# A change to a kernel

A Trainium2 kernel in Tile. Each change is traced through the code before it is run; then its result is given, and at the end why.

## The inputs

From the reference program:

~~~python
D_MODEL = 1024
BATCH = 1
SEQ = 2048
DEPTH = 1
PLE_DIM = 256
MLA_HEADS = 4
QK_NOPE_DIM = 128
QK_ROPE_DIM = 64
QK_HEAD_DIM = QK_NOPE_DIM + QK_ROPE_DIM
V_HEAD_DIM = 128
Q_LORA_RANK = 256
KV_LORA_RANK = 128
ROPE_THETA = 10000.0
MLA_WIDTH = MLA_HEADS * V_HEAD_DIM
Q_BLOCK = 128
MLSTM_HEADS = 4
MLSTM_HEAD_DIM = 128
MLSTM_WIDTH = MLSTM_HEADS * MLSTM_HEAD_DIM
CONV_WIDTH = 4
CHUNK = 64
D_MIX = MLA_WIDTH + MLSTM_WIDTH
IN_SIZES = (Q_LORA_RANK, KV_LORA_RANK, QK_ROPE_DIM, MLSTM_WIDTH, MLSTM_WIDTH, MLSTM_WIDTH, MLSTM_WIDTH, MLSTM_HEADS, MLSTM_HEADS)
D_IN = sum(IN_SIZES)
D_FF = ((8 * D_MODEL + 3 * 256 - 1) // (3 * 256)) * 256
EPS = 1e-6
kernel_name = "hymba_mla_mlstm_layer"
_drawn_inputs = setup_inputs
def setup_inputs(seed: int = 0) -> dict:
    key = jax.random.key(seed)
    ks = jax.random.split(key, 26)
    f32 = jnp.float32
    def nrm(k, shape, scale):
        return jax.random.normal(k, shape, f32) * scale
    def gain(k, shape):
        return 1.0 + 0.05 * jax.random.normal(k, shape, f32)
    L = DEPTH
    x = nrm(ks[0], (BATCH, SEQ, D_MODEL), 1.0)
    p = nrm(ks[1], (DEPTH, BATCH, SEQ, PLE_DIM), 1.0)
    offset = jax.random.randint(ks[2], (BATCH, 1), 0, 1024, dtype=jnp.int32)
    positions = (offset + jnp.arange(SEQ, dtype=jnp.int32)[None, :]).astype(jnp.int32)
    return {
        "x": x,
        "p": p,
        "positions": positions,
        "attn_pre_norm": gain(ks[3], (L, D_MODEL)),
        "attn_post_norm": gain(ks[4], (L, D_MODEL)),
        "w_in": nrm(ks[5], (L, D_MODEL, D_IN), D_MODEL ** -0.5),
        "q_norm": gain(ks[6], (L, Q_LORA_RANK)),
        "kv_norm": gain(ks[7], (L, KV_LORA_RANK)),
        "w_uq": nrm(ks[8], (L, Q_LORA_RANK, MLA_HEADS * QK_HEAD_DIM), Q_LORA_RANK ** -0.5),
        "w_ukv": nrm(ks[9], (L, KV_LORA_RANK, MLA_HEADS * (QK_NOPE_DIM + V_HEAD_DIM)), KV_LORA_RANK ** -0.5),
        "conv_w": nrm(ks[10], (L, CONV_WIDTH, 2 * MLSTM_WIDTH), CONV_WIDTH ** -0.5),
        "conv_b": nrm(ks[11], (L, 2 * MLSTM_WIDTH), 0.02),
        "gate_bias_i": nrm(ks[12], (L, MLSTM_HEADS), 0.1),
        "gate_bias_f": 3.0 + nrm(ks[13], (L, MLSTM_HEADS), 0.5),
        "mlstm_norm": gain(ks[14], (L, MLSTM_WIDTH)),
        "w_out": nrm(ks[15], (L, D_MIX, D_MODEL), D_MIX ** -0.5),
        "ffn_pre_norm": gain(ks[16], (L, D_MODEL)),
        "ffn_post_norm": gain(ks[17], (L, D_MODEL)),
        "w_gate": nrm(ks[18], (L, D_MODEL, D_FF), D_MODEL ** -0.5),
        "w_up": nrm(ks[19], (L, D_MODEL, D_FF), D_MODEL ** -0.5),
        "w_down": nrm(ks[20], (L, D_FF, D_MODEL), D_FF ** -0.5),
        "w_ple_proj": nrm(ks[21], (L, PLE_DIM, D_MODEL), PLE_DIM ** -0.5),
        "w_ple_gate": nrm(ks[22], (L, D_MODEL, D_MODEL), D_MODEL ** -0.5),
    }
def setup_inputs(seed=0):
    import zlib
    import numpy as np
    out = dict(_drawn_inputs(seed))
    spreads = {}
    factors = {'q_norm': 7.204,
     'kv_norm': 4.168,
     'conv_b': 28.607,
     'gate_bias_i': 200.0,
     'gate_bias_f': 30.832,
     'mlstm_norm': 8.0}
    for name, (base, spread) in spreads.items():
        noise = np.random.default_rng([zlib.crc32(name.encode()), seed]).standard_normal(out[name].shape)
        drawn = base * np.exp(spread * noise) if base else spread * noise
        out[name] = __import__('jax').numpy.asarray(drawn.astype(out[name].dtype))
    for name, factor in factors.items():
        out[name] = (out[name] * factor).astype(out[name].dtype)
    return out
~~~

## The kernel

This version passes the check below. Parts that the changes do not touch are left out, as marked.

~~~python
import math
from contextlib import ExitStack
import concourse.bass as bass
import concourse.tile as tile
from concourse import mybir
F32 = mybir.dt.float32
F32R = mybir.dt.float32r
I32 = mybir.dt.int32
AF = mybir.ActivationFunctionType
ALU = mybir.AluOpType
AX = mybir.AxisListType
PSUM = bass.MemoryType.PSUM
DRAM = bass.MemoryType.DRAM
P = 128
D = 1024
T = 2048
TB = 512
NB = T // TB
KD = D // P
DFF = 2816
KF = DFF // P
PLE = 256
H = 4
EPS = 1e-6
QK_SCALE = 192.0 ** -0.5
DH_SCALE = 128.0 ** -0.5
NEG = -1e30
MAGIC_RSQRT = float(0x5F3759DF)
MAGIC_ROUND = 12582912.0
def two_pi_parts():
    import numpy as np
    from fractions import Fraction
    pi = Fraction("3.14159265358979323846264338327950288419716939937510582097494459")
    rest, parts = 2 * pi, []
    for _ in range(6):
        e = math.floor(math.log2(float(rest)))
        step = Fraction(2) ** (e - 10)
        part = (rest // step) * step
        parts.append(float(part))
        rest -= part
    return parts
class Layer:
    def __init__(self, ctx, tc, a):
        self.ctx, self.tc, self.nc, self.a = ctx, tc, tc.nc, a
        self.later = []
    def pool(self, stack, name, bufs=1, space=None):
        kw = {} if space is None else {"space": space}
        return stack.enter_context(self.tc.tile_pool(name=name, bufs=bufs, **kw))
    def setup(self):
# ... lines 50 to 52 left out
        def const(name, shape):
            t = c.tile(shape, F32, name=name)
            nc.scalar.dma_start(out=t, in_=a[name])
            return t
# ... lines 57 to 60 left out
        self.ones = c.tile([P, P], F32, name="ones")
        nc.vector.memset(self.ones, 1.0)
        R = H * T // P
        self.cols = c.tile([P, 3, R], F32, name="g_cols")
        self.dec = c.tile([P, R], F32, name="g_dec")
        self.rmean = {}
        for n in (1024, 256, 128):
            self.rmean[n] = c.tile([P, 1], F32, name=f"rmean{n}")
            nc.vector.memset(self.rmean[n], 1.0 / n)
        dt = self.dram.tile
        self.lat_raw = [dt([3, P, TB], F32, name=f"lat_raw{b}") for b in range(NB)]
        self.lat = [dt([3, P, TB], F32, name=f"lat{b}") for b in range(NB)]
        self.kg = dt([72, T], F32, name="kg")
        self.qk = [dt([8, P, 2 * TB], F32, name=f"qk{i}") for i in range(2)]
        self.vT = [dt([H, P, 2 * TB], F32, name=f"vT{i}") for i in range(2)]
        self.so = [dt([H, P, 2 * TB], F32, name=f"so{i}") for i in range(2)]
        self.q_n = [dt([H, P, TB], F32, name=f"q_n{b}") for b in range(NB)]
        self.k_n = [dt([H, P, TB], F32, name=f"k_n{b}") for b in range(NB)]
        self.v_n = [dt([4, P, H * P], F32, name=f"v_n{b}") for b in range(NB)]
        self.q_r = [dt([2, P, TB], F32, name=f"q_r{b}") for b in range(NB)]
        self.k_r = [dt([64, TB], F32, name=f"k_r{b}") for b in range(NB)]
        self.mix = [dt([2 * H, P, TB], F32, name=f"mix{b}") for b in range(NB)]
        self.y1 = [dt([KD, P, TB], F32, name=f"y1_{b}") for b in range(NB)]
        self.h1 = [dt([KD, P, TB], F32, name=f"h1_{b}") for b in range(NB)]
        self.hf = [dt([KF, P, TB], F32, name=f"hf{b}") for b in range(NB)]
        self.y2 = [dt([KD, P, TB], F32, name=f"y2_{b}") for b in range(NB)]
        self.pj = [dt([KD, P, TB], F32, name=f"pj{b}") for b in range(NB)]
        self.f = [dt([KD, P, TB], F32, name=f"f{b}") for b in range(NB)]
        self.u = [dt([KD, P, TB], F32, name=f"u{b}") for b in range(2)]
        self.h2 = [dt([KD, P, TB], F32, name=f"h2_{b}") for b in range(NB)]
    def tt(self, eng, out, x, y, op):
        (self.nc.gpsimd if eng == "pool" else self.nc.vector).tensor_tensor(out=out, in0=x, in1=y, op=op)
    def split(self, src, hi, lo, hi_eng="act", lo_eng="dve"):
        if hi_eng == "act":
            self.nc.scalar.copy(out=hi, in_=src)
        else:
            self.nc.vector.tensor_copy(out=hi, in_=src)
        self.tt(lo_eng, lo, src, hi.bitcast(F32), ALU.subtract)
    def mm3(self, out, w, x, start, stop):
        mm = self.nc.tensor.matmul
        mm(out, w[0], x[0], start=start, stop=False)
        mm(out, w[0], x[1], start=False, stop=False)
        mm(out, w[1], x[0], start=False, stop=stop)
    def rsqrt(self, pool, name, m, shape):
        v = self.nc.vector
        y = pool.tile(shape, F32, name=name + "_y", bufs=2)
        b = pool.tile(shape, F32, name=name + "_b", bufs=2)
        v.tensor_scalar(y.bitcast(I32), m.bitcast(I32), -0.5, MAGIC_RSQRT, ALU.mult, ALU.add)
        for _ in range(3):
            v.tensor_tensor(b, y, y, ALU.mult)
            v.scalar_tensor_tensor(b, b, -0.5, m, ALU.mult, ALU.mult)
            v.scalar_tensor_tensor(y, b, 1.5, y, ALU.add, ALU.mult)
        return y
    def rms_begin(self, pool, acc, n, name="nrm"):
        nc = self.nc
        st = self.aux()
        for j in range(4):
            nc.tensor.matmul(st[:, j:j + 1], acc[:, j * P:(j + 1) * P], self.rmean[n], start=True, stop=True)
        m = pool.tile([P, 4], F32, name=name + "_m", bufs=2)
        nc.vector.tensor_scalar(m, st[:, 0:4], EPS, None, ALU.add)
        return self.rsqrt(pool, name, m, [P, 4])
    def rms_end(self, pool, y):
        nc = self.nc
        rb = self.aux()
        for j in range(4):
            dg = pool.tile([P, P], F32, name="nrm_dg", bufs=1)
            nc.vector.tensor_scalar(dg, self.ident, y[:, j:j + 1], None, ALU.mult)
            nc.tensor.matmul(rb[:, j * P:(j + 1) * P], self.ones, dg, start=True, stop=True)
        r = pool.tile([P, TB], F32, name="nrm_r", bufs=2)
        nc.scalar.copy(out=r, in_=rb)
        return r
    def rms_later(self, acc, n, then):
        def begin():
            y = self.rms_begin(self.g, acc, n)
            self.later.append(lambda: then(self.rms_end(self.g, y)))
        self.later.append(begin)
    def run_later(self):
        todo, self.later = self.later, []
        for f in todo:
            f()
    def bank(self):
        return self.ps.tile([P, TB], F32, name="ps")
    def aux(self):
        return self.psx.tile([P, TB], F32, name="psx")
    def square_sum(self, acc, src, first, eng="pool"):
        nc, g = self.nc, self.g
        if first:
            nc.scalar.activation(out=acc, in_=src, func=AF.Square)
            return
        sq = g.tile([P, TB], F32, name="sq", bufs=self.sq_bufs)
        nc.scalar.activation(out=sq, in_=src, func=AF.Square)
        self.tt(eng, acc, acc, sq, ALU.add)
    def acc_tile(self):
        return self.g.tile([P, TB], F32, name="acc", bufs=self.acc_bufs)
    def load(self, src):
        t = self.g.tile([P, TB], F32, name="ld", bufs=self.ld_bufs)
        self.nc.sync.dma_start(out=t, in_=src)
        return t
    def x_pair(self, src, lo_eng="dve"):
        g = self.g
        hi = g.tile([P, TB], F32R, name="xh", bufs=28)
        lo = g.tile([P, TB], F32R, name="xl", bufs=28)
        self.split(src, hi, lo, "act", lo_eng)
        return hi, lo
    def w_pair(self, src, n=TB, lo_eng="dve"):
        g = self.g
        hi = g.tile([P, TB], F32R, name="wh", bufs=self.w_bufs)
        lo = g.tile([P, TB], F32R, name="wl", bufs=self.w_bufs)
        self.split(src[:, :n], hi[:, :n], lo[:, :n], "act", lo_eng)
        return hi, lo
    def w_load(self, src, n=TB):
        t = self.g.tile([P, TB], F32, name="wr", bufs=self.wr_bufs)
        self.nc.sync.dma_start(out=t[:, :n], in_=src)
        return t
    def x_ops(self, get):
        g, tt = self.g, self.tt
        ops = [[] for _ in range(7)]
        for kk in range(4):
            b11, b12 = get(kk, 0), get(kk, 1)
            b21, b22 = get(4 + kk, 0), get(4 + kk, 1)
            t1 = g.tile([P, TB], F32, name="tt", bufs=2)
            t2 = g.tile([P, TB], F32, name="tt", bufs=2)
            ops[0].append(self.x_pair(b11, "pool"))
            tt("dve", t1, b12, b11, ALU.subtract)
            tt("dve", t2, b22, t1, ALU.subtract)
            ops[1].append(self.x_pair(t2, "pool"))
            ops[2].append(self.x_pair(b21, "pool"))
            tt("dve", b12, b22, b12, ALU.subtract)
            ops[3].append(self.x_pair(b12, "dve"))
            ops[4].append(self.x_pair(t1, "pool"))
            tt("dve", b21, t2, b21, ALU.subtract)
            ops[5].append(self.x_pair(b21, "dve"))
            ops[6].append(self.x_pair(b22, "pool"))
        return ops
    def w_ops(self, w1, w2):
        g, tt = self.g, self.tt
        a11, a12 = self.w_load(w1[:, 0:512]), self.w_load(w1[:, 512:1024])
        a21, a22 = self.w_load(w2[:, 0:512]), self.w_load(w2[:, 512:1024])
        def tmp():
            return g.tile([P, TB], F32, name="st", bufs=2)
        s1, s2 = tmp(), tmp()
        tt("pool", s1, a21, a22, ALU.add)
        o0 = self.w_pair(a11, lo_eng="pool")
        tt("dve", s2, s1, a11, ALU.subtract)
        o1 = self.w_pair(s2)
        o2 = self.w_pair(a12, lo_eng="pool")
        tt("pool", a21, a11, a21, ALU.subtract)
        o3 = self.w_pair(a21)
        o4 = self.w_pair(s1)
        o5 = self.w_pair(a22, lo_eng="pool")
        tt("dve", a12, a12, s2, ALU.subtract)
        o6 = self.w_pair(a12)
        return [o0, o1, o2, o3, o4, o5, o6]
    def strassen(self, xo, pairs, emit):
        nc, g, tt = self.nc, self.g, self.tt
        def ct():
            return g.tile([P, TB], F32, name="ct", bufs=self.ct_bufs)
        def prod(ps, w, x, kk, start, stop):
            s = slice(kk * P, (kk + 1) * P)
            self.mm3(ps, (w[0][:, s], w[1][:, s]), x[kk], start, stop)
        n = len(pairs)
        for j, (w1, w2) in enumerate(pairs):
            wo = self.w_ops(w1, w2)
            ps = [self.bank() for _ in range(7)]
            if j in (0, n - 1):
                for kk in range(4):
                    for i in range(7):
                        prod(ps[i], wo[i], xo[i], kk, kk == 0, kk == 3)
            else:
                for i in range(7):
                    for kk in range(4):
                        prod(ps[i], wo[i], xo[i], kk, kk == 0, kk == 3)
            self.run_later()
            p1, p6, p2, p7, p5, p4, p3 = ps
            c1, u2, c2, u3, c5, c22 = (ct() for _ in range(6))
            nc.scalar.copy(out=c1, in_=p1)
            tt("dve", u2, p6, c1, ALU.add)
            nc.scalar.copy(out=c2, in_=p2)
            tt("pool", c1, c2, c1, ALU.add)
            emit(j, 0, 0, c1)
            tt("dve", u3, p7, u2, ALU.add)
            nc.scalar.copy(out=c5, in_=p5)
            tt("dve", c22, p5, u3, ALU.add)
            emit(j, 1, 1, c22)
            tt("dve", u3, u3, p4, ALU.subtract)
            emit(j, 1, 0, u3)
            tt("pool", u2, c5, u2, ALU.add)
            tt("dve", u2, p3, u2, ALU.add)
            emit(j, 0, 1, u2)
    def phase1(self):
        nc, a, V = self.nc, self.a, self.vecs
        st = ExitStack()
        with st:
            g = self.g = self.pool(st, "inp")
            self.ps = self.pool(st, "ps", bufs=7, space=PSUM)
            self.psx = self.pool(st, "psx", bufs=1, space=PSUM)
            self.ld_bufs, self.w_bufs, self.ct_bufs = 5, 7, 8
            self.wr_bufs, self.acc_bufs, self.sq_bufs = 5, 2, 1
            halo = None
            rs, xo = {}, {}
            def x_src(k, b):
                return a["xT"][k, :, b * TB:(b + 1) * TB]
            def stats(t, get):
                acc = self.acc_tile()
                for k in range(KD):
                    self.square_sum(acc, get(k, t), k == 0, "pool" if k % 2 else "dve")
                return acc
            def next_u(t, r):
                for k in range(KD):
                    x = self.load(x_src(k, 2 + t))
                    nc.vector.scalar_tensor_tensor(x, x, V[:, k:k + 1], r, ALU.mult, ALU.mult)
                    nc.sync.dma_start(out=self.u[t][k], in_=x)
            def next_stats(t):
                acc = stats(t, lambda k, t: self.load(x_src(k, 2 + t)))
                self.rms_later(acc, 1024, lambda r: next_u(t, r))
            def ops(get):
                def unit(k, t):
                    x = get(k, t)
                    nc.vector.scalar_tensor_tensor(x, x, V[:, k:k + 1], rs[t], ALU.mult, ALU.mult)
                    return x
                return self.x_ops(unit)
            pw = [self.w_pair(self.w_load(a["w_ple_proj"][:, i * 512:(i + 1) * 512])) for i in range(4)]
            self.embed_proj(0, pw)
            first = {}
            def keep(k, t):
                if (k, t) not in first:
                    if k == 7:
                        x = g.tile([P, TB], F32, name="ld", bufs=self.ld_bufs)
                    else:
                        x = g.tile([P, TB], F32, name="xh" if k % 4 < 2 else "xl", bufs=28)
                    nc.sync.dma_start(out=x, in_=x_src(k, t))
                    first[k, t] = x
                return first[k, t]
            for k in (0, 4, 1, 5, 2, 6, 3, 7):
                for t in range(2):
                    keep(k, t)
            for t in range(2):
                rs[t] = self.rms_end(g, self.rms_begin(g, stats(t, keep), 1024))
            for b in range(1, NB):
                self.embed_proj(b, pw)
            xo = ops(keep)
            halo = self.project(0, xo, None, next_stats)
            self.rope_tables()
            self.up_proj(0)
            xo = self.x_ops(lambda k, t: self.load(self.u[t][k]))
            self.project(1, xo, halo, None)
            self.up_proj(1)
    def up_proj(self, tb):
        nc, a, g = self.nc, self.a, self.g
        lat = [[self.x_pair(self.load(self.lat[2 * tb + t][i]), "pool") for i in range(3)] for t in range(2)]
        def put(ps, dst):
            c = g.tile([P, TB], F32, name="ct", bufs=self.ct_bufs)
            nc.scalar.copy(out=c, in_=ps)
            nc.sync.dma_start(out=dst, in_=c)
        def weight(name, c0):
            return self.w_pair(self.w_load(a[name][:, c0:c0 + 512]), lo_eng="pool")
        wk, wv = weight("w_ukv", 0), weight("w_ukv", 512)
        for t in range(2):
            b = 2 * tb + t
            ckv = lat[t][2]
            for h in range(H):
                ps = self.bank()
                s = slice(h * P, (h + 1) * P)
                self.mm3(ps, (wk[0][:, s], wk[1][:, s]), ckv, True, True)
                put(ps, self.k_n[b][h])
            for j in range(4):
                ps = self.bank()
                s = slice(j * P, (j + 1) * P)
                self.mm3(ps, (ckv[0][:, s], ckv[1][:, s]), wv, True, True)
                put(ps, self.v_n[b][j])
        for i0 in (2, 0, 1):
            w = weight("w_uq", i0 * 512)
            for t in range(2):
                b = 2 * tb + t
                cq = lat[t]
                rot = []
                for i in range(2):
                    ps = self.bank()
                    for k in range(2):
                        s = slice((2 * i + k) * P, (2 * i + k + 1) * P)
                        self.mm3(ps, (w[0][:, s], w[1][:, s]), cq[k], k == 0, k == 1)
                    if i0 < 2:
                        put(ps, self.q_n[b][2 * i0 + i])
                    else:
                        rot.append(ps)
                if i0 == 2:
                    cs, sn = self.angles(b)
                    for z, (x, y, op) in enumerate(((0, 1, ALU.subtract), (1, 0, ALU.add))):
                        t1 = g.tile([P, TB], F32, name="ct", bufs=self.ct_bufs)
                        t2 = g.tile([P, TB], F32, name="ct", bufs=self.ct_bufs)
                        nc.vector.tensor_tensor(t1, rot[x], cs, ALU.mult)
                        nc.vector.tensor_tensor(t2, rot[y], sn, ALU.mult)
                        nc.gpsimd.tensor_tensor(t1, t1, t2, op)
                        nc.sync.dma_start(out=self.q_r[b][z], in_=t1)
                    self.rope_key(b, cs, sn)
    def angles(self, b):
        out = []
        for z in range(2):
            t = self.g.tile([P, TB], F32, name="ld", bufs=self.ld_bufs)
            for j in range(4):
                self.nc.sync.dma_start(out=t[32 * j:32 * j + 32, :], in_=self.cs[z, 32 * b:32 * b + 32, :])
            out.append(t)
        return out
    def rope_key(self, b, cs, sn):
        nc = self.nc
        tok = slice(b * TB, (b + 1) * TB)
        kc, ks = (self.g.tile([P, TB], F32, name="ld", bufs=self.ld_bufs) for _ in range(2))
        nc.sync.dma_start(out=kc[0:64], in_=self.kg[0:64, tok])
        nc.sync.dma_start(out=ks[0:32], in_=self.kg[32:64, tok])
        nc.sync.dma_start(out=ks[32:64], in_=self.kg[0:32, tok])
        nc.vector.tensor_tensor(kc[0:64], kc[0:64], cs[0:64], ALU.mult)
        nc.gpsimd.tensor_tensor(ks[0:64], ks[0:64], sn[0:64], ALU.mult)
        nc.vector.tensor_tensor(kc[0:32], kc[0:32], ks[0:32], ALU.subtract)
        nc.vector.tensor_tensor(kc[32:64], kc[32:64], ks[32:64], ALU.add)
        nc.sync.dma_start(out=self.k_r[b], in_=kc[0:64])
    def embed_proj(self, b, pw):
        nc, a, g = self.nc, self.a, self.g
        pp = []
        for k in range(2):
            x = g.tile([P, TB], F32, name="tt", bufs=2)
            nc.sync.dma_start(out=x, in_=a["pT"][k, :, b * TB:(b + 1) * TB])
            pp.append(self.x_pair(x, "pool"))
        for n in range(KD):
            ps = self.bank()
            for k in range(2):
                s = slice((2 * (n % 2) + k) * P, (2 * (n % 2) + k + 1) * P)
                self.mm3(ps, (pw[n // 2][0][:, s], pw[n // 2][1][:, s]), pp[k], k == 0, k == 1)
            c = g.tile([P, TB], F32, name="ct", bufs=self.ct_bufs)
            nc.scalar.copy(out=c, in_=ps)
            nc.sync.dma_start(out=self.pj[b][n], in_=c)
    def project(self, tb, xo, halo, between):
        nc, a, g, V = self.nc, self.a, self.g, self.vecs
        T2 = 2 * TB
        new_halo = g.tile([P, 8, 3], F32, name="halo", bufs=2)
        raws, acc_q, acc_kv = {}, {}, {}
        order = [(2, 3), (0, 1)] + [(4 + 2 * i, 5 + 2 * i) for i in range(8)]
        def normalise(b, idx, r, g0):
            for j, i in enumerate(idx):
                x = self.load(self.lat_raw[b][i])
                nc.vector.scalar_tensor_tensor(x, x, V[:, g0 + j:g0 + j + 1], r, ALU.mult, ALU.mult)
                nc.sync.dma_start(out=self.lat[b][i], in_=x)
        def emit(j, n, t, c):
            i = order[j][n]
            b = 2 * tb + t
            if tb == 1 and (j, n, t) == (3, 0, 0):
                self.gates()
            if between is not None and j in (5, 6) and (n, t) == (0, 0):
                between(j - 5)
            if i == 3:
                nc.sync.dma_start(out=self.kg[:, b * TB:(b + 1) * TB], in_=c[:72])
            elif i < 3:
                nc.sync.dma_start(out=self.lat_raw[b][i], in_=c)
                accs, last = (acc_kv, True) if i == 2 else (acc_q, t in acc_q)
                if t not in accs:
                    accs[t] = self.acc_tile()
                    self.square_sum(accs[t], c, True)
                else:
                    self.square_sum(accs[t], c, False)
                if last:
                    if i == 2:
                        self.rms_later(accs[t], 128, lambda r: normalise(b, (2,), r, 10))
                    else:
                        self.rms_later(accs[t], 256, lambda r: normalise(b, (0, 1), r, 8))
            elif i < 12:
                i -= 4
                if i not in raws:
                    raws[i] = [g.tile([P, T2 + 3], F32, name="raw", bufs=2), 0]
                    raw = raws[i][0]
                    if tb == 0:
                        nc.gpsimd.memset(raw[:, 0:3], 0.0)
                    else:
                        nc.gpsimd.tensor_copy(out=raw[:, 0:3], in_=halo[:, i, :])
                raw = raws[i][0]
                nc.scalar.copy(out=raw[:, 3 + t * TB:3 + (t + 1) * TB], in_=c)
                raws[i][1] += 1
                if raws[i][1] == 2:
                    nc.gpsimd.tensor_copy(out=new_halo[:, i, :], in_=raw[:, T2:T2 + 3])
                    cw = self.convp[:, 5 * i:5 * i + 5]
                    for o in (0, TB):
                        cv = g.tile([P, TB], F32, name="cv", bufs=1)
                        nc.scalar.activation(out=cv, in_=raw[:, o:o + TB], func=AF.Identity,
                                             scale=cw[:, 0:1], bias=cw[:, 4:5])
                        for k in range(1, 4):
                            nc.vector.scalar_tensor_tensor(cv, raw[:, o + k:o + k + TB], cw[:, k:k + 1], cv,
                                                           ALU.mult, ALU.add)
                        nc.scalar.activation(out=cv, in_=cv, func=AF.Silu)
                        nc.sync.dma_start(out=self.qk[tb][i, :, o:o + TB], in_=cv)
            elif i < 16:
                nc.sync.dma_start(out=self.vT[tb][i - 12, :, t * TB:(t + 1) * TB], in_=c)
            else:
                h = i - 16
                nc.scalar.activation(out=c, in_=c, func=AF.Sigmoid)
                nc.gpsimd.tensor_tensor(c, c, V[:, 11 + h:12 + h].broadcast_to([P, TB]), ALU.mult)
                nc.sync.dma_start(out=self.so[tb][h, :, t * TB:(t + 1) * TB], in_=c)
        w = a["w_in"]
        self.strassen(xo, [(w[p], w[q]) for p, q in order], emit)
        return new_halo
    def rope_tables(self):
        nc, a, g = self.nc, self.a, self.g
        v, stt, ts, tt = nc.vector, nc.vector.scalar_tensor_tensor, nc.vector.tensor_scalar, nc.vector.tensor_tensor
        c2 = two_pi_parts()
        def tl(name, dt=F32):
            return g.tile([P, TB], dt, name="xh", bufs=28)
        pos = tl("pos", I32)
        for b in range(NB):
            nc.scalar.dma_start(out=pos[32 * b:32 * b + 32, :],
                                in_=a["positions"][b * TB:(b + 1) * TB].partition_broadcast(32))
        r = tl("r")
        ropec = g.tile([P, 1], F32, name="ropec")
        nc.scalar.dma_start(out=ropec, in_=a["ropec"])
        v.tensor_copy(out=r, in_=pos)
        ts(r, r, ropec[:, 0:1], None, ALU.mult)
        k, kh, kl = tl("k"), tl("kh", F32R), tl("kl")
        for parts in (c2, c2[:4]):
            ts(k, r, 1.0 / (2.0 * math.pi), MAGIC_ROUND, ALU.mult, ALU.add)
            ts(k, k, MAGIC_ROUND, None, ALU.subtract)
            v.tensor_copy(out=kh, in_=k)
            tt(kl, k, kh.bitcast(F32), ALU.subtract)
            for c in parts:
                stt(r, kh.bitcast(F32), -c, r, ALU.mult, ALU.add)
                stt(r, kl, -c, r, ALU.mult, ALU.add)
        h, z, s, co = tl("h"), tl("z"), tl("s"), tl("c")
        ts(h, r, 0.5, None, ALU.mult)
        tt(z, h, h, ALU.mult)
        f = math.factorial
        ts(s, z, 1.0 / f(13), None, ALU.mult)
        for d, sg in ((11, -1), (9, 1), (7, -1), (5, 1), (3, -1)):
            stt(s, s, sg / f(d), z, ALU.add, ALU.mult)
        stt(s, s, 1.0, h, ALU.add, ALU.mult)
        ts(co, z, 1.0 / f(12), None, ALU.mult)
        for d, sg in ((10, -1), (8, 1), (6, -1), (4, 1), (2, -1)):
            stt(co, co, sg / f(d), z, ALU.add, ALU.mult)
        ts(co, co, 1.0, None, ALU.add)
        sin, cos = k, kl
        stt(sin, s, 2.0, co, ALU.mult, ALU.mult)
        stt(cos, s, -2.0, s, ALU.mult, ALU.mult)
        ts(cos, cos, 1.0, None, ALU.add)
        self.cs = self.dram.tile([2, P, TB], F32, name="cs")
        nc.scalar.dma_start(out=self.cs[0], in_=cos)
        nc.scalar.dma_start(out=self.cs[1], in_=sin)
    def phase2(self):
        nc, a = self.nc, self.a
        st = ExitStack()
        with st:
# ... lines 505 to 509 left out
            self.Cst = mp.tile([P, H, 130], F32, name="Cst", bufs=2)
            nc.vector.memset(self.Cst, 0.0)
            self.mask2 = mp.tile([P, P], F32, name="mask2")
            nc.sync.dma_start(out=self.mask2, in_=a["mask_sl"])
            self.vaug = []
            for i in range(3):
                t = mp.tile([P, H, 130], F32, name=f"vaug{i}")
# ... lines 517 to 519 left out
    def gates(self):
        nc, a, gp = self.nc, self.a, self.g
        v, act = nc.vector, nc.scalar.activation
        NC = T // P
        R = H * NC
        def g(name, shape=(R, P)):
            return gp.tile(list(shape), F32, name="g_" + name, bufs=1)
        rows = []
        for _ in range(2):
            x = gp.tile([P, 4, P], F32, name="ct", bufs=self.ct_bufs)
# ... lines 530 to 532 left out
        self.rd = self.dram.tile([2, R, P], F32, name="g_rd")
# ... lines 534 to 548 left out
        ag = self.dram.tile([2, R], F32, name="g_ag")
# ... lines 550 to 561 left out
        md = self.dram.tile([3, R], F32, name="g_md")
# ... lines 563 to 582 left out
    def mlstm(self, gi):
        nc, mp = self.nc, self.mp
        v, mm = nc.vector, nc.tensor.matmul
        NC = T // P
        half, o2 = divmod(gi * 256, 2 * TB)
        b, off = divmod(gi * 256, TB)
        def bank():
            return self.psM.tile([P, TB], F32, name="ps_m")
        qk = mp.tile([P, 8, 256], F32, name="qk", bufs=2)
        nc.sync.dma_start(out=qk, in_=self.qk[half].rearrange("i p t -> p i t")[:, :, o2:o2 + 256])
        so = mp.tile([P, H, 256], F32, name="so", bufs=1)
        nc.sync.dma_start(out=so, in_=self.so[half].rearrange("h p t -> p h t")[:, :, o2:o2 + 256])
        vt = mp.tile([P, H, 256], F32, name="vt", bufs=1)
        nc.sync.dma_start(out=vt, in_=self.vT[half].rearrange("h p t -> p h t")[:, :, o2:o2 + 256])
        hb = mp.tile([P, 2, H, P], F32, name="hb", bufs=1)
        ss = mp.tile([P, 8], F32, name="ss", bufs=2)
        for cc in range(2):
# ... lines 600 to 607 left out
            mxb = mp.tile([P, H, P], F32, name="mxb", bufs=2)
            inb = mp.tile([P, H, P], F32, name="inb", bufs=2)
# ... lines 610 to 623 left out
            kw = mp.tile([P, H, P], F32, name="kw", bufs=1)
            v.tensor_tensor(kw, k_ps.rearrange("p (h l) -> p h l", l=P), cols[1].broadcast_to([P, H, P]), ALU.mult)
            Cn = mp.tile([P, H, 130], F32, name="Cst", bufs=2)
            dn = mp.tile([P, H], F32, name="dn", bufs=2)
# ... lines 628 to 648 left out
            for h in range(H):
                sq = mp.tile([P, P], F32, name="hsq", bufs=2)
                nc.scalar.activation(out=sq, in_=hb[:, cc, h], func=AF.Square, accum_out=ss[:, 4 * cc + h:4 * cc + h + 1])
            self.Cst = Cn
        m = mp.tile([P, 8], F32, name="hm", bufs=2)
# ... lines 654 to 657 left out
        o = mp.tile([P, H, 256], F32, name="mo", bufs=1)
# ... lines 659 to 665 left out
    def attention(self, st):
        nc, a = self.nc, self.a
        ap = self.ap = self.pool(st, "attn")
        self.identr = ap.tile([P, P], F32R, name="identr")
        nc.vector.tensor_copy(out=self.identr, in_=self.ident)
        mraw = ap.tile([P, 384], F32, name="mraw")
        nc.sync.dma_start(out=mraw, in_=a["mask_qk"])
        self.mask = ap.tile([P, 384], F32R, name="mask")
        nc.vector.tensor_copy(out=self.mask, in_=mraw)
        self.pz = []
        for s in range(2):
            t = ap.tile([P, 2, 256], F32R, name=f"pz{s}")
# ... lines 678 to 680 left out
        for h in range(H):
            self.kn, self.vn = [], []
            for qb in range(NB):
                self.kn.append(self.fetch(self.k_n[qb][h], "kn", 6))
                self.vn.append(self.fetch(self.v_n[qb][:, :, h * P:(h + 1) * P].rearrange("t p d -> p t d"), "vn", 6))
                if h == 0:
                    raw = ap.tile([P, TB], F32, name="araw", bufs=3)
                    for z in range(2):
                        nc.sync.dma_start(out=raw[64 * z:64 * z + 64], in_=self.k_r[qb])
                    hi, lo = (ap.tile([P, TB], F32R, name=f"kr{s}_{qb}") for s in range(2))
# ... lines 691 to 695 left out
    def fetch(self, src, name, bufs):
        ap = self.ap
        raw = ap.tile([P, TB], F32, name="araw", bufs=3)
        if len(src.shape) == 3:
            self.nc.sync.dma_start(out=raw.rearrange("p (t d) -> p t d", d=P), in_=src)
        else:
            self.nc.sync.dma_start(out=raw, in_=src)
        hi = ap.tile([P, TB], F32R, name=name + "h", bufs=bufs)
        lo = ap.tile([P, TB], F32R, name=name + "l", bufs=bufs)
        self.split(raw, hi, lo, "act", "pool")
        return hi, lo
    def attend(self, h, qb):
# ... lines 708 to 711 left out
        raw = ap.tile([P, TB], F32, name="araw", bufs=3)
        for z in range(4):
            nc.sync.dma_start(out=raw[32 * z:32 * z + 32], in_=self.q_r[qb][z % 2, 32 * h:32 * h + 32])
        qr = ap.tile([P, TB], F32R, name="qr", bufs=2)
        nc.scalar.copy(out=qr, in_=raw)
        nc.gpsimd.tensor_tensor(qr[64:128], raw[64:128], qr[64:128].bitcast(F32), ALU.subtract)
        nch = qb + 1
        mx = ap.tile([P, 4, nch], F32, name=f"mx{nch}", bufs=2)
        sm = ap.tile([P, 4, nch], F32, name=f"sm{nch}", bufs=2)
        pt = {}
        for j in range(4):
            qs = slice(j * P, (j + 1) * P)
            for c in range(nch):
# ... lines 725 to 727 left out
                s_ps = self.psS.tile([P, TB], F32, name="ps_s")
# ... lines 729 to 732 left out
                mm(o, qr[:, qs], kr[c][0][:, :n], start=False, stop=False)
                mm(o, qr[:, qs], kr[c][1][:, :n], start=False, stop=not diag)
                if diag:
                    if j == 0:
                        mm(s_ps[:, 0:256], self.identr, self.mask[:, 128:384], start=False, stop=True)
                    else:
                        mm(s_ps[:, (j - 1) * P:(j + 1) * P], self.identr, self.mask[:, 0:256], start=False, stop=True)
                v.tensor_reduce(mx[:, j, c:c + 1], s_ps[:, :w], axis=AX.X, op=ALU.max, negate=True)
                p = pt[j, c] = ap.tile([P, TB], F32, name="p", bufs=22)
                nc.scalar.activation(out=p[:, :w], in_=s_ps[:, :w], func=AF.Exp,
                                     bias=mx[:, j, c:c + 1], accum_out=sm[:, j, c:c + 1])
        fac = ap.tile([P, 4, nch], F32, name=f"fac{nch}", bufs=2)
        if nch == 1:
            v.reciprocal(fac, sm)
        else:
            rs = ap.tile([P, 4], F32, name="rs", bufs=2)
            mn = ap.tile([P, 4], F32, name="mn", bufs=2)
# ... lines 750 to 756 left out
        for c in range(nch):
            for j in range(4):
                w = (j + 1) * P if c == qb else TB
                sl = pt[j, c][:, :w]
                if (j + 2 * c) % 5 < 2:
                    v.tensor_scalar(sl, sl, fac[:, j, c:c + 1], None, ALU.mult)
                else:
                    nc.gpsimd.tensor_tensor(sl, sl, fac[:, j, c:c + 1].broadcast_to([P, w]), ALU.mult)
        o_ps = self.psO.tile([P, TB], F32, name="ps_o")
        nkt = 4 * qb + 4
        for kt in range(nkt):
            j0 = max(0, kt - 4 * qb)
            t_ps = self.psT.tile([P, TB], F32, name="ps_t")
            kc = slice((kt % 4) * P, (kt % 4 + 1) * P)
            for j in range(j0, 4):
                nc.tensor.transpose(t_ps[:, j * P:(j + 1) * P], pt[j, kt // 4][:, kc], self.ident)
# ... lines 773 to 776 left out
            else:
                th = ap.tile([P, TB], F32R, name="pth", bufs=3)
                tl = ap.tile([P, TB], F32R, name="ptl", bufs=3)
                ph, pl = th[:, c0:], tl[:, c0:]
                a0, b0 = c0, 0
            nc.scalar.copy(out=ph[:, b0:], in_=t_ps[:, c0:])
            v.tensor_tensor(pl[:, b0:], t_ps[:, c0:], ph[:, b0:].bitcast(F32), ALU.subtract)
            vk = (vn[kt // 4][0][:, kc], vn[kt // 4][1][:, kc])
            self.mm3(o_ps[:, a0:], vk, (ph, pl), kt == 0, kt == nkt - 1)
        o = ap.tile([P, TB], F32, name="ao", bufs=2)
        nc.scalar.copy(out=o, in_=o_ps)
        nc.sync.dma_start(out=self.mix[qb][h], in_=o)
    def phase3(self):
        nc, a, V = self.nc, self.a, self.vecs
        st = ExitStack()
        with st:
            g = self.g = self.pool(st, "ffn")
            self.ps = self.pool(st, "ps", bufs=7, space=PSUM)
            self.psx = self.pool(st, "psx", bufs=1, space=PSUM)
            self.ld_bufs, self.w_bufs, self.ct_bufs = 5, 7, 8
            self.wr_bufs, self.acc_bufs, self.sq_bufs = 5, 4, 1
            rf, f_done = {}, []
            self.h2_done = 0
            def linear(xo, w, nt, tb, dst, accs, copy_eng="act"):
                for t in range(2):
                    accs[2 * tb + t] = self.acc_tile()
                seen = set()
                def emit(j, n, t, c):
                    b = 2 * tb + t
                    nc.sync.dma_start(out=dst[b][2 * j + n], in_=c)
                    self.square_sum(accs[b], c, b not in seen)
                    seen.add(b)
                self.strassen(xo, [(w[2 * j], w[2 * j + 1]) for j in range(nt // 2)], emit)
            acc1 = {}
            def first_norm(b, r):
                acc = self.acc_tile()
                for n in range(KD):
                    y = self.load(self.y1[b][n])
                    x = self.load(a["xT"][n, :, b * TB:(b + 1) * TB])
                    nc.vector.scalar_tensor_tensor(y, y, V[:, 16 + n:17 + n], r, ALU.mult, ALU.mult)
                    nc.vector.tensor_tensor(y, y, x, ALU.add)
                    nc.sync.dma_start(out=self.h1[b][n], in_=y)
                    self.square_sum(acc, y, n == 0)
                if b < 2:
                    self.later.append(lambda: rf.__setitem__(b, self.rms_begin(g, acc, 1024, f"rf{b}")))
                else:
                    self.rms_later(acc, 1024, lambda r: make_f(b, r))
            def make_f(b, r):
                for n in range(KD):
                    x = self.load(self.h1[b][n])
                    nc.vector.scalar_tensor_tensor(x, x, V[:, 24 + n:25 + n], r, ALU.mult, ALU.mult)
                    nc.sync.dma_start(out=self.f[b][n], in_=x)
                f_done.append(b)
            for tb in range(2):
                xo = self.x_ops(lambda k, t: self.load(self.mix[2 * tb + t][k]))
                linear(xo, a["w_out"], KD, tb, self.y1, acc1)
                for b in (2 * tb, 2 * tb + 1):
                    self.rms_later(acc1[b], 1024, lambda r, b=b: first_norm(b, r))
            for tb in range(2):
                def get(k, t):
                    b = 2 * tb + t
                    x = self.load(self.h1[b][k])
                    nc.vector.scalar_tensor_tensor(x, x, V[:, 24 + k:25 + k], r[t], ALU.mult, ALU.mult)
                    return x
                if tb == 0:
                    while 1 not in rf:
                        self.run_later()
                    r = [self.rms_end(g, rf[t]) for t in range(2)]
                    self.gate_up(0, self.x_ops(get))
                else:
                    while 3 not in f_done:
                        self.run_later()
                    self.gate_up(1, self.x_ops(lambda k, t: self.load(self.f[2 + t][k])))
            for b in range(NB):
                xs = [self.x_pair(self.load(self.hf[b][k]), "pool" if k % 3 == 0 else "dve") for k in range(KF)]
                acc = self.acc_tile()
                for n in range(KD):
                    ps = self.bank()
                    for k0 in range(0, KF, 4):
                        kn = min(4, KF - k0)
                        w = self.w_load(a["w_down"][n][:, k0 * P:(k0 + kn) * P], kn * P)
                        w = self.w_pair(w, kn * P, "pool" if k0 % 8 else "dve")
                        for k in range(kn):
                            s = slice(k * P, (k + 1) * P)
                            self.mm3(ps, (w[0][:, s], w[1][:, s]), xs[k0 + k], k0 + k == 0, k0 + k == KF - 1)
                    if n in (2, 4):
                        self.run_later()
                    y = g.tile([P, TB], F32, name="ct", bufs=self.ct_bufs)
                    nc.vector.tensor_copy(out=y, in_=ps)
                    nc.sync.dma_start(out=self.y2[b][n], in_=y)
                    self.square_sum(acc, y, n == 0)
                self.rms_later(acc, 1024, lambda r, b=b: self.second_norm(b, r))
            for tb in range(2):
                while self.h2_done < 2 * tb + 2:
                    self.run_later()
                self.embed(tb, self.x_ops(lambda k, t: self.load(self.h2[2 * tb + t][k])))
    def second_norm(self, b, r):
        nc, V = self.nc, self.vecs
        for n in range(KD):
            y, h = self.load(self.y2[b][n]), self.load(self.h1[b][n])
            nc.vector.scalar_tensor_tensor(y, y, V[:, 32 + n:33 + n], r, ALU.mult, ALU.mult)
            nc.gpsimd.tensor_tensor(y, y, h, ALU.add)
            nc.sync.dma_start(out=self.h2[b][n], in_=y)
        self.h2_done = b + 1
    def gate_up(self, tb, xo):
        nc, a, g = self.nc, self.a, self.g
        sil, up = {}, {}
        def emit(j, n, t, c):
            if n == 0:
                nc.scalar.activation(out=c, in_=c, func=AF.Silu)
                sil[t] = c
            else:
                up[t] = c
            if t in sil and t in up:
                s = sil.pop(t)
                self.tt("pool" if t else "dve", s, up.pop(t), s, ALU.mult)
                nc.sync.dma_start(out=self.hf[2 * tb + t][j], in_=s)
        self.strassen(xo, [(a["w_gate"][j], a["w_up"][j]) for j in range(KF)], emit)
    def embed(self, tb, xo):
        nc, a, g = self.nc, self.a, self.g
        def emit(j, n, t, c):
            i = 2 * j + n
            b = 2 * tb + t
            nc.scalar.activation(out=c, in_=c, func=AF.Sigmoid)
            p, x = self.load(self.pj[b][i]), self.load(self.h2[b][i])
            nc.vector.tensor_tensor(p, p, c, ALU.mult)
            nc.gpsimd.tensor_tensor(p, p, x, ALU.add)
            nc.sync.dma_start(out=a["outT"][i, :, b * TB:(b + 1) * TB], in_=p)
        w = a["w_ple_gate"]
        self.strassen(xo, [(w[2 * j], w[2 * j + 1]) for j in range(KD // 2)], emit)
def layer(tc, a, phases=3):
    with ExitStack() as ctx:
        k = Layer(ctx, tc, a)
        k.setup()
        for i in range(1, phases + 1):
            getattr(k, f"phase{i}")()
        return k
def layout(inp):
    import numpy as np
    n = {k: np.asarray(v) for k, v in inp.items()}
    f = lambda x: np.ascontiguousarray(x)
    c128 = lambda v: v.reshape(-1, P).T
    def tiles(w):
        K, N = w.shape
        return w.reshape(K // P, P, N // P, P).transpose(2, 1, 0, 3).reshape(N // P, P, K)
    a = {}
    a["xT"] = f(n["x"][0].T.reshape(KD, P, T))
    a["pT"] = f(n["p"][0, 0].T.reshape(2, P, T))
    a["positions"] = f(n["positions"][0].astype(np.int32))
    w = n["w_in"][0]
# ... lines 927 to 941 left out
    a["w_ple_gate"] = f(tiles(n["w_ple_gate"][0]))
    a["w_ple_proj"] = f(tiles(n["w_ple_proj"][0]).transpose(1, 0, 2).reshape(P, 2048))
    vecs = np.zeros((P, 48), np.float32)
    for o, nm in ((0, "attn_pre_norm"), (8, "q_norm"), (10, "kv_norm"), (11, "mlstm_norm"),
# ... lines 946 to 953 left out
    a["ropec"] = f(np.tile(inv, 4)[:, None])
# ... lines 955 to 960 left out
def kernel(**inputs):
# ... lines 962 to 967 left out
    for name, v in arrays.items():
        aps[name] = nc.dram_tensor(name, v.shape, mybir.dt.from_np(v.dtype), kind="ExternalInput").ap()
    aps["outT"] = nc.dram_tensor("outT", (KD, P, T), F32, kind="ExternalOutput").ap()
# ... lines 971 to 976 left out
~~~

## The check

Each version is built for the chip and then run in the instruction-level simulator with its race detector on. The run must end, and the outputs must be finite and agree with the reference within bounds. A version can fail by a data race, a semaphore race, a deadlock, NaN or inf, wrong values, a read of memory that it has not written, or a refusal by the build. The simulator fills memory that was never written with NaN and refuses most reads of bytes that still belong to an earlier tile. Tile gives a tile its slot at its first write; tiles of one tag take their slots in the order in which the code first writes them, while other ready work may be reordered; a deadlock over slots is found when the kernel is built.

## Change 1, to the kernel above

~~~diff
--- before.py
+++ after.py
@@ -84,7 +84,6 @@
         self.h1 = [dt([KD, P, TB], F32, name=f"h1_{b}") for b in range(NB)]
         self.hf = [dt([KF, P, TB], F32, name=f"hf{b}") for b in range(NB)]
         self.y2 = [dt([KD, P, TB], F32, name=f"y2_{b}") for b in range(NB)]
-        self.pj = [dt([KD, P, TB], F32, name=f"pj{b}") for b in range(NB)]
         self.f = [dt([KD, P, TB], F32, name=f"f{b}") for b in range(NB)]
         self.u = [dt([KD, P, TB], F32, name=f"u{b}") for b in range(2)]
         self.h2 = [dt([KD, P, TB], F32, name=f"h2_{b}") for b in range(NB)]
@@ -226,10 +225,14 @@
                 for kk in range(4):
                     for i in range(7):
                         prod(ps[i], wo[i], xo[i], kk, kk == 0, kk == 3)
+                    if kk == 1:
+                        self.run_later()
             else:
                 for i in range(7):
                     for kk in range(4):
                         prod(ps[i], wo[i], xo[i], kk, kk == 0, kk == 3)
+                    if i == 3:
+                        self.run_later()
             self.run_later()
             p1, p6, p2, p7, p5, p4, p3 = ps
             c1, u2, c2, u3, c5, c22 = (ct() for _ in range(6))
@@ -279,8 +282,7 @@
                     nc.vector.scalar_tensor_tensor(x, x, V[:, k:k + 1], rs[t], ALU.mult, ALU.mult)
                     return x
                 return self.x_ops(unit)
-            pw = [self.w_pair(self.w_load(a["w_ple_proj"][:, i * 512:(i + 1) * 512])) for i in range(4)]
-            self.embed_proj(0, pw)
+            self.rope_tables()
             first = {}
             def keep(k, t):
                 if (k, t) not in first:
@@ -296,11 +298,8 @@
                     keep(k, t)
             for t in range(2):
                 rs[t] = self.rms_end(g, self.rms_begin(g, stats(t, keep), 1024))
-            for b in range(1, NB):
-                self.embed_proj(b, pw)
             xo = ops(keep)
             halo = self.project(0, xo, None, next_stats)
-            self.rope_tables()
             self.up_proj(0)
             xo = self.x_ops(lambda k, t: self.load(self.u[t][k]))
             self.project(1, xo, halo, None)
@@ -373,21 +372,6 @@
         nc.vector.tensor_tensor(kc[0:32], kc[0:32], ks[0:32], ALU.subtract)
         nc.vector.tensor_tensor(kc[32:64], kc[32:64], ks[32:64], ALU.add)
         nc.sync.dma_start(out=self.k_r[b], in_=kc[0:64])
-    def embed_proj(self, b, pw):
-        nc, a, g = self.nc, self.a, self.g
-        pp = []
-        for k in range(2):
-            x = g.tile([P, TB], F32, name="tt", bufs=2)
-            nc.sync.dma_start(out=x, in_=a["pT"][k, :, b * TB:(b + 1) * TB])
-            pp.append(self.x_pair(x, "pool"))
-        for n in range(KD):
-            ps = self.bank()
-            for k in range(2):
-                s = slice((2 * (n % 2) + k) * P, (2 * (n % 2) + k + 1) * P)
-                self.mm3(ps, (pw[n // 2][0][:, s], pw[n // 2][1][:, s]), pp[k], k == 0, k == 1)
-            c = g.tile([P, TB], F32, name="ct", bufs=self.ct_bufs)
-            nc.scalar.copy(out=c, in_=ps)
-            nc.sync.dma_start(out=self.pj[b][n], in_=c)
     def project(self, tb, xo, halo, between):
         nc, a, g, V = self.nc, self.a, self.g, self.vecs
         T2 = 2 * TB
@@ -793,7 +777,7 @@
             g = self.g = self.pool(st, "ffn")
             self.ps = self.pool(st, "ps", bufs=7, space=PSUM)
             self.psx = self.pool(st, "psx", bufs=1, space=PSUM)
-            self.ld_bufs, self.w_bufs, self.ct_bufs = 5, 7, 8
+            self.ld_bufs, self.w_bufs, self.ct_bufs = 5, 7, 7
             self.wr_bufs, self.acc_bufs, self.sq_bufs = 5, 4, 1
             rf, f_done = {}, []
             self.h2_done = 0
@@ -894,14 +878,35 @@
         self.strassen(xo, [(a["w_gate"][j], a["w_up"][j]) for j in range(KF)], emit)
     def embed(self, tb, xo):
         nc, a, g = self.nc, self.a, self.g
+        pp = []
+        for t in range(2):
+            for k in range(2):
+                x = self.load(a["pT"][k, :, (2 * tb + t) * TB:(2 * tb + t + 1) * TB])
+                hi = g.tile([P, TB], F32R, name="acc", bufs=self.acc_bufs)
+                lo = g.tile([P, TB], F32R, name="ppl", bufs=4)
+                self.split(x, hi, lo, "act", "pool")
+                pp.append((hi, lo))
+        wp = {}
         def emit(j, n, t, c):
             i = 2 * j + n
             b = 2 * tb + t
+            if j not in wp:
+                wp.clear()
+                wp[j] = self.w_pair(self.w_load(a["w_ple_proj"][:, j * 512:(j + 1) * 512]))
+            w = wp[j]
+            ps = self.aux()
+            for k in range(2):
+                s = slice((2 * n + k) * P, (2 * n + k + 1) * P)
+                self.mm3(ps, (w[0][:, s], w[1][:, s]), pp[2 * t + k], k == 0, k == 1)
             nc.scalar.activation(out=c, in_=c, func=AF.Sigmoid)
-            p, x = self.load(self.pj[b][i]), self.load(self.h2[b][i])
-            nc.vector.tensor_tensor(p, p, c, ALU.mult)
-            nc.gpsimd.tensor_tensor(p, p, x, ALU.add)
-            nc.sync.dma_start(out=a["outT"][i, :, b * TB:(b + 1) * TB], in_=p)
+            nc.vector.tensor_tensor(c, ps, c, ALU.mult)
+            if i < 4 and t == 1:
+                nc.vector.tensor_tensor(c, c, self.load(self.h2[b][i]), ALU.add)
+            else:
+                hi, lo = xo[0][i] if i < 4 else xo[6 if t else 2][i - 4]
+                nc.vector.tensor_tensor(c, c, hi.bitcast(F32), ALU.add)
+                nc.gpsimd.tensor_tensor(c, c, lo.bitcast(F32), ALU.add)
+            nc.sync.dma_start(out=a["outT"][i, :, b * TB:(b + 1) * TB], in_=c)
         w = a["w_ple_gate"]
         self.strassen(xo, [(w[2 * j], w[2 * j + 1]) for j in range(KD // 2)], emit)
 def layer(tc, a, phases=3):
~~~

### Trace

1. Hunks in order.
   - `pj` DRAM tiles go.
   - `strassen` gains a `run_later` after `kk == 1` or `i == 3`; this touches `psx`, `nrm_*`, `ld`, `acc`.
   - `rope_tables` moves ahead of `keep`; nine tiles of tag `xh`.
   - `embed_proj` and its calls go.
   - Phase 3 `ct_bufs` goes from 8 to 7.
   - `embed` builds `pp` (tag `acc`, 4 slots, and new tag `ppl`, 4 slots), loads `wp[j]` (tags `wr`, `wh`, `wl`), multiplies into `aux()` and adds h2 from `xo` halves or a load.

2. Is `pj` still read? The printed users were `embed_proj`, which wrote it, and the old `emit`, which read it; both are gone. `pw` has no other printed reader. Closed.

3. What does the middle `run_later` run? The queue is swapped out before it is walked, so work appended by a function waits for the next call.
   - `project`, j=0: both calls find it empty; the emits queue kv begins for t=0,1.
   - j=1: the middle call runs two `rms_begin`, giving two `nrm_y` in two slots. The end call runs both `rms_end` plus `normalise`. The emits then queue q0 and q1.
   - j=2: the same for q.
   - j=5 and j=6 queue `next_stats`; j=7 empties the queue, before the last pair j=9. `u` is thus written before `x_ops` reads it.
   - `acc` has 2 slots here: kv0 and kv1 are read by matmuls emitted before q0 and q1 are first written. No cycle.

4. Phase 3, tb=1 of `linear`. The j=0 middle call reads acc b0 and b1; the end call runs `first_norm(0)` and `first_norm(1)`, whose accumulators are first written before those of b2 and b3. Live tiles are fn0, fn1, b2 and b3: four of four, with b0 and b1 already read. The j=1 middle call reads fn0 and fn1 into `rf`. In `gate_up(0)`, j=0 begins and ends b2 and b3, and j=1 reads their new accumulators and runs `make_f`. `nrm_r` has two slots; the earlier pair was consumed by `x_ops(get)` beforehand. Closed.

5. `psx` has one slot. A begin fills `st`, read by one VectorE instruction; an end fills `rb`, read by one ScalarE copy. Neither reader depends on the surrounding seven banks `ps`, so placing them between products adds no circular wait through those banks. Each aux tile is a whole bank apart from the accumulating banks, so its start flags clear no other group's bits.

6. `rope_tables` first: it reads `positions` and `ropec`, both inputs, and writes `self.cs`, which only `angles` reads, in `up_proj`. Slots of `xh`, taken as a rotation: rope 0..8; `keep` puts k=0,4,1,5 for two t in 9..16; pairs 1..20 take 17..27 and 0..8. Pair 21 takes slot 9 (k=0, t=0), finished at kk=0; pair 28 takes slot 16 (k=5, t=1), finished at kk=1.
   For `xl`: `keep` takes 0..5 (k=2,6,3), and pairs 1..22 take 6..27. Pair 27 (`ops[5]`, kk=3) takes k=3, t=0, last read by t1's subtraction. Pair 28 takes k=3, t=1, last read by `ops[3]`. All those readers come earlier. Closed.

7. `ct` at 7: one j writes c1, u2, c2, u3, c5, c22, six tiles. `gate_up` keeps `sil` and `up` only within one j: (0,0) c1, (1,1) c22, (1,0) u3 finishes t=0, (0,1) u2 finishes t=1. The next j takes the seventh and then freed slots. Closed.

8. `pp` on tag `acc` in `embed(0)`: could it wait on itself? Down-projection accumulators b0..b3 come first. Those of b0..b2 were read at n=2 of the following b, and `second_norm(2)` at n=4 of b=3 makes `h2_done` 3, so the `while` does not run. Accumulator b3 is therefore still unread when `pp` is written: three splits find slots, and the fourth needs b3's.
   Its reader is `rms_begin`, run at j=0, kk==1. Those matmuls need acc b3, `rmean` and `psx`, whose previous tile `rb` has already been copied. They need no `pp`, no `ld` and no weight. The first product reading `pp` is in `emit`, after both `run_later` calls and after the `st` and `rb` uses of `psx`. Ready work may be issued past the waiting split, so the edge runs one way. The fourth split holds only one `ld` slot; `second_norm(3)` loads wait behind it, but the begin does not. This closes as a wait, not a cycle.
   For `embed(1)`, the second `run_later` of j=0 has set `h2_done` to 4, and the old `pp` were last read at j=3.

9. `wp`: at j=0 the `w_ops` pairs fill seven slots of `wh` and `wl`. `wp[0]` takes o0's slot after its products, which do not depend on `wp`. At j=1, o0..o5 take o1..o6's slots, and o6 takes `wp[0]`'s after its emits. At j=3 it is the same. `wr` serves one extra load. Closed.

10. Indices. The old slice was `pw[n//2]` with `2*(n%2)+k`; now j and local n give the same columns. `pp[2*t+k]` is appended t outer, k inner. In `xo`: `ops[0]` is k<4, t=0; `ops[2]` is k≥4, t=0, split before `b21` is overwritten; `ops[6]` is k≥4, t=1. For i<4, t=1, `ops[3]` holds a difference, and the code loads h2 instead. For j=3, (1,1): i=7, `xo[6][3]`. Correct. The hi and lo sum restores h2 to about the split's residual.

11. Are c and the operands legal? c1 is emitted after u2 and the c1 sum used it, c22 is final, and u3 is emitted after its last reader. `tensor_tensor(c, ps, c)` has one PSUM input, which the Trainium skill's PSUM page allows for VectorE; GpSimd reads only SBUF here. The `local w` in `emit` does not disturb the outer name. `embed(1)` rewrites `xh` and `xl` after the new reads in `emit` release them.

12. Space in phase 3. 2048-byte tiles: xh 28, xl 28, wh 7, wl 7, ld 5, wr 5, ct 7, acc 4, sq 1, tt 2, st 2, nrm_r 2, ppl 4 = 102, or 208896 B. `nrm_dg` 512 gives 209408. Nine small tags by two, at 32 B, add 576: 209984 B. The limit is about 212992 B, and constants are partly left out; the printed ones are `ones` 512, `g_cols` 768, `g_dec` 256 and three `rmean` tiles at 32 B each.
    Phase 1, which fits beside the same constants, has 98 such tiles (200704), two `raw` (about 8256), `nrm_dg` 512, halo 192, small 192 and `ropec` 32: 209888 B, plus the `g_` tiles of `gates`, 512 B each at default shape. One such tile already exceeds phase 3's sum. Their uses are left out, but a helper made for them leaves little doubt.

13. Weighing: no certain fault follows. The riskiest access is the fourth `hi` on tag `acc` while accumulator b3 is unread; it is closed by `if kk == 1: self.run_later()`, whose matmuls depend on no `pp` tile and precede the first `emit`. The thin space margin is second. The forecast is a pass.

Verdict before the run: it passes the check (chance of passing: 84 in 100).

### Result

The version passed the check.

## Why change 1 passed

A near version deadlocked:

~~~text
DeadlockException: Deadlock detected!
Tile psx_25124 (needed by I-25125, InstMatmult from kernel.py::100) is waiting for a slot of tag 'psx' (without tag= or offset=, a tile's tag is its name) of pool 'psx' (bufs=1); all of that tag's slots are held by psx_25037.
Tile nrm_r_25050 (needed by I-25051, InstTensorCopy from kernel.py::129) is waiting for a slot of tag 'nrm_r' (without tag= or offset=, a tile's tag is its name) of pool 'ffn' (bufs=2); all of that tag's slots are held by nrm_r_24864, nrm_r_24870.
[cut]
~~~

From that version to this one:

~~~diff
--- before.py
+++ after.py
@@ -778,5 +778,5 @@
             self.ps = self.pool(st, "ps", bufs=7, space=PSUM)
             self.psx = self.pool(st, "psx", bufs=1, space=PSUM)
-            self.ld_bufs, self.w_bufs, self.ct_bufs = 6, 7, 7
+            self.ld_bufs, self.w_bufs, self.ct_bufs = 5, 7, 7
             self.wr_bufs, self.acc_bufs, self.sq_bufs = 5, 4, 1
             rf, f_done = {}, []
@@ -884,5 +884,5 @@
                 x = self.load(a["pT"][k, :, (2 * tb + t) * TB:(2 * tb + t + 1) * TB])
                 hi = g.tile([P, TB], F32R, name="acc", bufs=self.acc_bufs)
-                lo = g.tile([P, TB], F32R, name="nrm_r" if t == 0 else "ppl", bufs=2)
+                lo = g.tile([P, TB], F32R, name="ppl", bufs=4)
                 self.split(x, hi, lo, "act", "pool")
                 pp.append((hi, lo))
~~~

The place most easily broken is j=0 of `embed(0)`. Accumulator b3 is still queued, so `rms_begin` runs at `kk == 1` and `rms_end` in the second `run_later`, after `pp` exists. `rms_end` fills `rb` in the only `psx` slot, and its copy needs an `nrm_r` slot. Every later `emit` then needs `psx`.

The near version put the two `lo` tiles for t=0 under `nrm_r`, a tag with two slots. Their last readers are the `emit` matmuls up to j=3. The message shows both waits of that circle: `nrm_r_25050` waits while `nrm_r_24864` and `nrm_r_24870` hold both slots, and `psx_25124` waits on `psx_25037`. The message does not name the holders, but its numbers fit if each tile and each instruction takes one. From `psx_25037` to `nrm_r_25050` are the twelve numbers of four `dg` tiles, four multiplies and four matmuls, so `psx_25037` is `rb`. The two `nrm_r` holders lie six apart, as one turn of the `pp` loop makes them (two tiles and a load, one more tile, two split instructions); two `rms_end` calls would lie further apart. Counting on through `second_norm(3)` and the first `emit` gives 25124 for its `aux()` tile.

Here `name="ppl", bufs=4` holds all four `lo` tiles apart, so `nrm_r` serves only norms and the copy can run. The other differing line, `ld_bufs` from 6 to 5, frees no `nrm_r` slot; it makes room, since with six the sum of step 12 would be 212032 bytes and the printed constants would carry it past the limit of about 208 KiB. The rule is in the code and the message: a tile that lives through all emits must not fill a tag that later work before the first emit needs, where the emits wait for that work (here through the only `psx` slot).

The `hi` tiles do share tag `acc`, but only the fourth waits, for b3. Its reader `rms_begin` needs no `pp` tile.

On a chip. No chip run of this version is shown, and a pass in the simulator leaves that open.

The trace in hindsight. The forecast was right. Step 8 decided most of it: four `acc` slots, b3 unread, reader at `kk == 1`. It names "the `st` and `rb` uses of `psx`" but never follows `rb` to its `nrm_r` slot in `embed(0)`; step 4 checked `nrm_r` only around `gate_up`. Step 8 is false in "`second_norm(3)` loads wait behind it": the pending split holds one of five `ld` slots and four stay usable; those loads' results wait on `r`. The recount of step 12 holds: 102 tiles, 209984 bytes, against 209888 before the `g_` tiles. Its fit rested on left-out constants and `gates`; the build settles that. Step 6 assumed a rotation of slots, and its numbers recount correctly.

To carry over. When long-lived operands borrow a tag from a helper, list every deferred call that still runs before their last reader, and check that each can get a slot of that tag, including the tile that drains a single PSUM slot.
